# A change to a kernel

A Trainium2 kernel in raw Bass. Each change is traced through the code before it is run; then its result is given, and at the end why.

## The inputs

From the reference program:

~~~python
D_MODEL = 2048
BATCH = 1
SEQ = 256
DEPTH = 2
CHUNK = 64
N_MIXERS = 3
EPS = 1e-6
DA_HEAD_DIM = 128
DA_HEADS = D_MODEL // (2 * DA_HEAD_DIM)
DA_VALUE_DIM = 2 * DA_HEAD_DIM
Q_BLOCK = 128
S5_GROUP = 16
S5_GROUPS = D_MODEL // S5_GROUP
S5_STATE = 64
S5_DT_MIN = 0.001
S5_DT_MAX = 0.1
RET_QK_DIM = 256
RET_HEADS = D_MODEL // RET_QK_DIM
RET_V_DIM = 2 * RET_QK_DIM
ROPE_BASE = 10000.0
D_FF = 4 * D_MODEL
N_A = (DEPTH + N_MIXERS - 1) // N_MIXERS
N_B = (DEPTH + N_MIXERS - 2) // N_MIXERS
N_C = DEPTH // N_MIXERS
F32 = jnp.float32
DEPTH_2 = 1
FOX_HEAD_DIM = 128
FOX_WIDTH = D_MODEL // 2
FOX_HEADS = FOX_WIDTH // FOX_HEAD_DIM
RWKV_HEAD_DIM = 64
RWKV_WIDTH = D_MODEL // 2
RWKV_HEADS = RWKV_WIDTH // RWKV_HEAD_DIM
DECAY_LORA = max(32, int(round(D_MODEL ** 0.5 * 1.8 / 32)) * 32)
AAA_LORA = max(32, int(round(D_MODEL ** 0.5 * 1.8 / 32)) * 32)
RMS_EPS = 1e-6
GN_EPS = 64e-5
L2_EPS = 1e-12
FOX_COLS = sum(FOX_SIZES)
RWKV_COLS = sum(RWKV_SIZES)
def setup_inputs(seed=0):
    out = dict(first_inputs(seed))
    for name, value in second_inputs(seed + 1).items():
        if name != "x":
            out[name + "_2"] = value
    return out
def setup_inputs(seed=0):
    import zlib
    import numpy as np
    out = dict(_drawn_inputs(seed))
    spreads = {}
    factors = {'a_subln': 3.411,
     'b_a_re': 64.0,
     'b_a_im': 30.12,
     'b_log_dt': 36.576,
     'b_b_re': 41.192,
     'b_b_im': 44.288,
     'b_c_re': 42.984,
     'b_c_im': 45.912,
     'fox_forget_bias_2': 21.92,
     'rwkv_w2_2': 4.965,
     'rwkv_a0_2': 5.784,
     'rwkv_r_k_2': 3.746,
     'rwkv_ln_w_2': 4.389,
     'rwkv_ln_b_2': 8.0}
    for name, (base, spread) in spreads.items():
        noise = np.random.default_rng([zlib.crc32(name.encode()), seed]).standard_normal(out[name].shape)
        drawn = base * np.exp(spread * noise) if base else spread * noise
        out[name] = __import__('jax').numpy.asarray(drawn.astype(out[name].dtype))
    for name, factor in factors.items():
        out[name] = (out[name] * factor).astype(out[name].dtype)
    return out
~~~

## The kernel

This version passes the check below. Parts that the changes do not touch are left out, as marked.

~~~python
import math
from contextlib import ExitStack
import concourse.bass as bass
from concourse import mybir
F32 = mybir.dt.float32
F32R = mybir.dt.float32r
U16 = mybir.dt.uint16
ALU = mybir.AluOpType
ACT = mybir.ActivationFunctionType
AX = mybir.AxisListType.X
P = 128
S = 256
MT = S // P
D = 2048
KT = D // P
NW = 512
UK = 2
# ... lines 18 to 37 left out
F_SCALE = F_HD ** -0.5
R_HD = 64
R_HEADS = H1 // R_HD
R_PAIRS = R_HEADS // 2
LORA = 96
LC = F_HEADS + 2 * LORA
GN_EPS = 64e-5
L2_EPS = 1e-12
# ... lines 46 to 51 stand in the diff
S5_PAIRS = S5_GROUPS // 2
TWO_PI_A = 6.28125
TWO_PI_B = 8117.0 / 2 ** 22
TWO_PI_C = 2 * math.pi - TWO_PI_A - TWO_PI_B
ROUND = 1.5 * 2 ** 23
PI_BELOW = 3.1415925
S5_STEPS = 41
S5_PHASES = 35
# ... lines 60 to 85 left out
    def mark(self, sem, ins, *name):
        self.passed += 1
        assert self.value[name] == self.passed, (name, self.passed, self.value[name])
        ins.then_inc(sem, 1)
# ... lines 90 to 124 left out
        sums, turns, probs, scores = n >= 3, 2 <= n <= F_ITEMS + 1, 1 <= n <= F_ITEMS, n < F_ITEMS
# ... lines 126 to 133 left out
def rwkv_steps():
    pe, act, dve = [], [], [("one",)]
    for m in range(MT):
# ... lines 137 to 142 left out
        dve += [("kkh", m), ("rh", m), ("bh", m), ("kh", m), ("bt", m), ("kt", m)]
        dve += [("zz", i) for i in range(MT)] * (m == 0)
    ends = [[("mu", m), ("nm", m), ("yc", m), ("y2", m), ("vs", m), ("bv", m), ("sr", m), ("yn", m), ("yw", m),
# ... lines 146 to 148 left out
    for m in range(MT):
# ... lines 150 to 152 left out
        dve += [(name, m, k) for k in range(2) for name in ("gi", "x0", "xi")] + [("xt", m, k) for k in range(2)]
        for lv in range(1, LEVELS + 2):
            for k in range(2):
                pe += [("G", m, lv, k)] if lv <= LEVELS else []
                pe += [("H", m, lv, k)]
                dve += [("Q", m, lv, k, i) for i in range(2)] if lv <= LEVELS else []
                dve += early[lv] if m and k and lv in early else []
# ... lines 160 to 172 stand in the diff
    return pe, act, dve
def s5_steps():
    pe, act, dve, pool = [], [("p", 0)], [], []
    for k in range(S5_B + 5):
        turns, states = [("u0", k), ("u", k)] * (k < S5_B), [("g", k - 1)] * (1 <= k <= S5_B)
        pe += (states + turns if k < 4 else turns + states) + [("y", k - 4)] * (4 <= k < S5_B + 4)
        pe += [("h", (k - 6) // 2)] * (k >= 6 and k % 2 == 0)
# ... lines 180 to 203 left out
def build(nc, I, out):
    with ExitStack() as ctx:
# ... lines 206 to 214 left out
        def at(region, offset_kib, name, shape, dt=F32):
# ... lines 216 to 259 left out
        FW = at("mix", 16, "FW", [P, S5_HP, 2, 5 * S5_C])
# ... lines 261 to 299 left out
        kr = at("hid", 8, "kr", [P, MT, H1])
        vr = at("hid", 16, "vr", [P, MT, H1])
        zb = at("hid", 24, "zb", [P, MT, H1])
        kkrT = [at("mix", 16 * m, f"kkrT{m}", [P, R_PAIRS, 2, P]) for m in range(MT)]
# ... lines 304 to 313 left out
        bt = [at("mix", 36, "bt0", [P, H1]), at("gain", 4, "bt1", [P, H1])]
        par = at("gain", 0, "par", [P, H1])
        tmp = at("gain", 4, "tmp", [P, H1])
        A4 = [at("xt", 8 + 16 * e, f"A4{e}", [P, 8, 4, TC]) for e in range(2)]
# ... lines 318 to 321 left out
        nU = [at("mix", 32, "nU0", [P, H1]), at("hid", 0, "nU1", [P, H1])]
        nW = at("mix", 40, "nW", [P, H1])
        MM = at("mix", 44, "MM", [P, 2, R_PAIRS, R_HD])
        ST = at("gain", 0, "ST", [P, 2, R_PAIRS, R_HD])
        yy = [at("hid", 4, "yy0", [P, H1]), at("mix", 32, "yy1", [P, H1])]
# ... lines 327 to 353 left out
        lamT = sb("lamT", [P, MT, R_PAIRS, 2])
# ... lines 355 to 373 left out
        RPE, RACT, RDVE = Steps(rpe_names), Steps(ract_names), Steps(rdve_names)
# ... lines 375 to 405 left out
        acc = [[ctx.enter_context(nc.psum_tensor(f"acc{a}{m}", [P, NW], F32)) for m in range(MT)] for a in range(2)]
# ... lines 407 to 481 left out
        shift_mul = sem("shift_mul")
# ... lines 483 to 489 left out
        r_pe, r_act, r_dve = sem("r_pe"), sem("r_act"), sem("r_dve")
# ... lines 491 to 501 left out
        def _(sp):
# ... lines 503 to 524 left out
            def stream_mlp(w1, w2, lead, tail=None):
# ... lines 526 to 533 left out
                for b in range(FB):
# ... lines 535 to 541 left out
                    for v in range(4):
                        for p in range(UNITS):
# ... lines 544 to 548 left out
                            rows = w2[b * D + j * UK * P:b * D + (j + 1) * UK * P, c * NW:(c + 1) * NW]
# ... lines 550 to 593 left out
            for q in range(QT):
                cols = slice(q * NW, (q + 1) * NW)
                sp.dma_start(X[:, :, cols], I["x"][0].rearrange("(m p) n -> p m n", p=P)[:, :, cols]).then_inc(x_in[q], 16)
                if q:
                    sp.dma_start(gain[:, cols], I["norm_mix"][0:1, cols].broadcast_to([P, NW])).then_inc(gain_first[q], 16)
# ... lines 599 to 644 left out
            for j in range(UNITS):
                if j == 5:
                    turn_fox(2)
                rows = w[j * UK * P:(j + 1) * UK * P]
                sp.wait_ge(split_done, c0 * UNITS + j + 1)
                sp.dma_start(raw[:, j % RAW, :, 0:F_HEADS],
                             rows[:, 4 * H1:4 * H1 + F_HEADS].rearrange("(k p) n -> p k n", p=P)).then_inc(raw_in[j % RAW], 16)
                sp.dma_start(raw[:, j % RAW, :, F_HEADS:LC],
                             rows[:, 8 * H1 + F_HEADS:8 * H1 + LC].rearrange("(k p) n -> p k n", p=P)).then_inc(raw_in[j % RAW], 16)
# ... lines 654 to 673 left out
        def _(pool):
# ... lines 675 to 738 left out
            def s5_tables():
# ... lines 740 to 785 left out
                def squared():
                    nonlocal e0, flip
                    new = epow[:, flip]
                    flip = 1 - flip
                    ta, tb = ptmp[:, 0, 0:2 * S5_PAIRS].rearrange("p (c n) -> p c n", c=2), ptmp[:, 1, 0:S5_PAIRS]
# ... lines 791 to 801 left out
                for a in range(2):
                    for lvl in range(3):
                        w = 1 << lvl
                        sh = [P, 2, S5_PAIRS, w]
                        old, new = powr[:, a, :, :, 0:w], powr[:, a, :, :, w:2 * w]
                        by = [e0[:, c].unsqueeze(1).unsqueeze(3).broadcast_to(sh) for c in range(2)]
                        ta, tb = [ptmp[:, c, 0:2 * S5_PAIRS * w].rearrange("p (c n w) -> p c n w", c=2, w=w) for c in range(2)]
# ... lines 809 to 840 left out
                ta, tb = four(tmul[:, 0]), four(tmul[:, 1])
                for i in range(S5_PAIRS // 8):
                    b = i % 2
                    pairs = slice(8 * i, 8 * i + 8)
# ... lines 845 to 852 left out
                    pool.dma_start(r_dram[:, pairs], tmade[:, b]).then_inc(phases_out[b], 16)
                    g, e = i // S5_L, i % S5_L
                    rows = slice(64 * g + 16 * e, 64 * g + 16 * e + 16)
                    src = k_dram.rearrange("h q (a g c) n -> g c (h q a) n", a=4, g=2)[g][:, :, 0:(S5_L - e) * S5_C]
                    pool.dma_start(Tt[rows, :, e * S5_C:], src).then_inc(toep_in, 16)
                    if i == 5:
                        pool.dma_start(gain[:], norms[2].broadcast_to([P, D])).then_inc(gain_in, 16)
                for b in range(2):
                    pool.wait_ge(phases_out[b], 16 * 4)
                for q in range(QT):
                    h, cols = q // 2, slice((q % 2) * NW, (q % 2 + 1) * NW)
                    for m in range(MT):
                        pool.wait_ge(xn_done, MT * (QT * 2 + q) + m + 1)
                        rows = slice(64 * h + 32 * m, 64 * h + 32 * m + 32)
                        for e in range(S5_L):
                            pool.dma_start(U2[rows, e, cols], xn[e:P:S5_L, m, q * NW:(q + 1) * NW]).then_inc(u_in[q], 16)
# ... lines 869 to 940 left out
            def previous_tokens():
                for n in range(8):
# ... lines 943 to 947 left out
                    if n:
                        pool.dma_start(mixmu[:], I["rwkv_shift_mix_2"][:, n * NW:(n + 1) * NW].broadcast_to([P, NW])).then_inc(mixmu_in, 16)
            def delta_parameters():
                def bcast(name, dst, s):
                    pool.dma_start(dst, I[name].broadcast_to([P, H1])).then_inc(s, 16)
# ... lines 953 to 960 left out
                for m in range(MT):
                    if m:
                        pool.wait_ge(r_dve, RDVE["kt", m - 1])
                        bcast("rwkv_k_k_2", par[:], r_par_in)
                    pool.wait_ge(r_dve, RDVE["kk0", m])
                    bcast("rwkv_k_a_2", par[:], r_par_in)
                    pool.wait_ge(r_dve, RDVE["ka", m])
                    pool.dma_start(par[:], I["rwkv_r_k_2"].rearrange("o h n -> o (h n)").broadcast_to([P, H1])).then_inc(r_par_in, 16)
                pool.wait_ge(r_pe, RPE["L", 0])
                bcast("rwkv_ln_w_2", lnw[:], r_ln_in)
                bcast("rwkv_ln_b_2", lnb[:], r_ln_in)
            for n, g in enumerate(norms):
# ... lines 973 to 980 left out
                if n and n != 2:
                    pool.dma_start(gain[:], g.broadcast_to([P, D])).then_inc(gain_in, 16)
                if n == 4:
                    pool.dma_start(gain2[:], I["norm_gain_2"][0:1].broadcast_to([P, D])).then_inc(gain_in, 16)
# ... lines 985 to 997 left out
        def _(pe):
            t = Tally()
            def product(c, fill, par, aH, aL, mid=None, first=None, n=NW, between=None, slots=SLOTS):
                pe.wait_ge(acc_free, fill * 2 + 2)
                for j in range(UNITS):
# ... lines 1003 to 1009 left out
                    for u in range(UK):
                        k = j * UK + u
                        for m in range(MT):
                            rows, bank = slice(m * P, m * P + P), acc[par][m][:, 0:n]
# ... lines 1014 to 1016 left out
                    for u in range(UK):
                        k = j * UK + u
                        for m in range(MT):
                            rows, bank = slice(m * P, m * P + P), acc[par][m][:, 0:n]
# ... lines 1021 to 1060 left out
            def mlp(after=None, tail=False):
# ... lines 1062 to 1065 left out
                def paired(b, after, by_pe):
                    c, fill = b * 8 + (c0 + 4), b * 8 + (f0 + 4)
                    for p, (h, j) in enumerate(PAIRED):
# ... lines 1069 to 1077 left out
                        for u in range(UK):
                            k = j * UK + u
                            for m in range(MT):
                                rows, bank = slice(m * P, m * P + P), acc[h][m][:]
# ... lines 1082 to 1084 left out
                        for u in range(UK):
                            k = j * UK + u
                            for m in range(MT):
                                rows, bank = slice(m * P, m * P + P), acc[h][m][:]
# ... lines 1089 to 1321 left out
            def first_unit(j):
# ... lines 1323 to 1326 left out
                for u in range(UK):
                    k = GLU_FIRST[j] * UK + u
                    for m in range(MT):
                        rows = slice(m * P, m * P + P)
# ... lines 1331 to 1333 left out
                for u in range(UK):
                    k = GLU_FIRST[j] * UK + u
                    for m in range(MT):
                        rows = slice(m * P, m * P + P)
# ... lines 1338 to 1439 left out
            C = [tp[0], tp[1], wk[0], wk[1]]
            C = [b[:].rearrange("p a s -> p (a s)") for b in C]
            B = [acc[0][0], acc[0][1], acc[1][0], acc[1][1]]
            B = [b[:] for b in B] + C
            def wait(name_act=None, name_dve=None):
                if name_act:
                    pe.wait_ge(r_act, RACT[name_act])
                if name_dve:
                    pe.wait_ge(r_dve, RDVE[name_dve])
            def prep_lin(m):
                pe.wait_ge(r_low_in[m], 64)
                wait(name_dve=("one",))
                if m:
                    wait(("T", m - 1, 7))
# ... lines 1454 to 1459 left out
                RPE.mark(r_pe, last, "lin", m)
            def prep_cum(m):
                wait(name_dve=("sgL", m))
                wait(("siga", m))
# ... lines 1464 to 1469 left out
                RPE.mark(r_pe, last, "cum", m)
            def prep_tot(m):
                wait(("E3", m))
                for p in range(R_PAIRS):
                    last = nc.tensor.matmul(C[3][:, 2 * p:2 * p + 2], sg[m][:, p * P:p * P + P], tot[:], start=True, stop=True)
                RPE.mark(r_pe, last, "tot", m)
            def prep_turn(m, part):
                wait(("T", m, 3) if part else ("E3", m))
                pairs = ((kkh[m][:], "kkh"), (rr[:, m], "rh")) if part else ((E1[m][:], "bh"), (E2[m][:], "kh"))
                for i, (src, name) in enumerate(pairs):
                    wait(name_dve=(name, m))
                    for q in range(2):
                        if not part and i and q:
                            wait(("lam", m))
# ... lines 1484 to 1486 left out
                        RPE.mark(r_pe, last, "T", m, 4 * part + 2 * i + q)
# ... lines 1488 to 1508 left out
            pe.wait_ge(r_act, RACT["T", 1, 7])
# ... lines 1510 to 1512 left out
            half = [slice(0, TC), slice(TC, P)]
            quads = [(a, b) for a in range(2) for b in range(2)]
            heads = sorted(range(R_HEADS), key=lambda h: (h % 8, h))
            nat = lambda h: 2 * (h % 8) + h // 8
            head = lambda h: slice(nat(h) * R_HD, (nat(h) + 1) * R_HD)
            place = lambda p, c, lv: half[1 - c] if p % 2 and lv in (2, 4) else half[c]
            for m in range(MT):
                for j in range(4):
# ... lines 1521 to 1527 stand in the diff
                        pe.wait_ge(group_free, t.group + 6)
                    b0 = (0, 2, 6, 4)[j]
                    for pp in range(2):
                        for v in range(2):
                            for e, c in quads:
                                p = 2 * j + pp
                                o = B[b0 + e][half[c], (2 * pp + v) * P:(2 * pp + v + 1) * P]
                                last = nc.tensor.matmul(o, bkT[m][half[e], p, v, half[c]], kkrT[m][half[e], p, :, half[c]],
                                                        start=True, stop=True)
                    RPE.mark(r_pe, last, "A", m, j)
                wait(name_dve=("A", m, 1, 1))
                for p in range(R_PAIRS):
                    for e, c in quads:
                        last = nc.tensor.matmul(B[2 * e][half[c], p * TC:(p + 1) * TC], kkrT[m][half[e], p, 0, half[c]],
                                                bkT[m][half[e], p, 0, half[c]], start=True, stop=True)
                RPE.mark(r_pe, last, "L", m)
                wait(name_dve=("A", m, 3, 1))
                for h in range(R_HEADS):
                    for c in range(2):
                        last = nc.tensor.matmul(B[6 + h // 8][half[c], (h % 8) * TC:(h % 8 + 1) * TC], A4[h // 8][half[c], h % 8, 2],
                                                vr[half[c], m, head(h)], start=True, stop=True)
                RPE.mark(r_pe, last, "AV", m)
                for lv in range(LEVELS + 1):
                    q = QO[m] if lv % 2 else QE
                    for k in range(2):
                        if lv:
                            wait(("H", m, lv, k, 1), ("Q", m, lv, k, 1))
                        else:
                            wait(("AV", m, 1) if k else None, ("xi", m, k))
                        if lv < LEVELS:
                            for p in range(8):
                                cols = slice((p // 2) * TC, (p // 2 + 1) * TC)
                                for c in range(2):
                                    r = place(p, c, lv)
                                    g = XG[k][r, p, 1] if lv else A4[k][r, p, 0]
                                    last = nc.tensor.matmul(B[2 * k + p % 2][place(p, c, lv + 1), cols], g, q[r, 8 * k + p],
                                                            start=True, stop=True)
                            RPE.mark(r_pe, last, "G", m, lv + 1, k)
                        for p in range(8):
                            for c in range(2):
                                r = place(p, c, lv)
                                if 0 < lv < LEVELS - 1:
                                    x, cols = XG[k][r, p], slice((p // 2) * P, (p // 2 + 1) * P)
                                else:
                                    x, cols = XG[k][r, p, 0] if lv else A4[k][r, p, 0], slice((p // 2) * TC, (p // 2 + 1) * TC)
                                last = nc.tensor.matmul(B[4 + 2 * k + p % 2][place(p, c, lv + 1), cols], q[r, 8 * k + p], x,
# ... lines 1574 to 1639 stand in the diff
                pe.wait_ge(mix_done, 2 * c + 2)
                turn_stg(g0 + 2 * c, c % 2)
            for c in range(4):
                for j in range(UNITS):
                    par = j // HALF
                    if j % HALF == 0:
                        pe.wait_ge(acc_free, (f0 + 2 * c + par) * 2 + 2)
                        if par and c:
                            mixed_turn(c - 1)
                        elif par:
                            pe.wait_ge(r_dve, RDVE["ob", 1])
# ... lines 1651 to 1656 left out
                    for u in range(UK):
                        k = j * UK + u
                        for m in range(MT):
                            rows, bank = slice(m * P, m * P + P), acc[par][m][:]
                            nc.tensor.matmul(bank, xH[:, k, rows], wH[:, j % SPLIT, u], start=k % 8 == 0, stop=False)
                            nc.tensor.matmul(bank, xL[:, k, rows], wH[:, j % SPLIT, u], start=False, stop=False)
                    pe.wait_ge(split_done, (c0 + c) * UNITS + (j + 1 + RAW))
                    for u in range(UK):
                        k = j * UK + u
                        for m in range(MT):
                            rows, bank = slice(m * P, m * P + P), acc[par][m][:]
                            last = nc.tensor.matmul(bank, xH[:, k, rows], wL[:, j % SPLIT, u], start=False, stop=k % 8 == 7)
# ... lines 1669 to 1679 left out
            def last_high(j, m):
                for u in range(UK):
                    k, rows = j * UK + u, slice(m * P, m * P + P)
                    nc.tensor.matmul(acc[1][m][:], hH[:, k, rows], wH[:, j % SPLIT, u], start=k == 0, stop=False)
                    nc.tensor.matmul(acc[1][m][:], hL[:, k, rows], wH[:, j % SPLIT, u], start=False, stop=False)
            def last_low(j, m):
                for u in range(UK):
                    k, rows = j * UK + u, slice(m * P, m * P + P)
                    last = nc.tensor.matmul(acc[1][m][:], hH[:, k, rows], wL[:, j % SPLIT, u], start=False, stop=k == KT - 1)
# ... lines 1689 to 1707 left out
        def _(act):
            t = Tally()
            def split(c, half, small=False, units=None):
                for j in units or range(half * HALF, half * HALF + HALF):
# ... lines 1712 to 1715 left out
                    nc.scalar.copy(wH[:, j % SPLIT, :, 0:n], raw[:, j % RAW, :, 0:n]).then_inc(high_done, 1)
# ... lines 1717 to 1761 left out
            def high(n, nh, bank, dst):
                act.wait_ge(group_done, n + 1 - t.missed)
                nc.scalar.copy(dst, tp[bank][:]).then_inc(group_high, 1)
# ... lines 1765 to 1788 left out
            def lead_high(q):
                if q < QT - 1 and t.norm > 1:
                    act.wait_ge(lead_in[q], 16 * (LEADS.index(t.norm - 1) + 1))
                for g in (2 * q, 2 * q + 1):
                    if q < QT - 1 and t.norm > 1:
                        nc.scalar.copy(xH[:, 2 * g:2 * g + 2], xT[:, 2 * g:2 * g + 2]).then_inc(group_high, 1)
# ... lines 1795 to 1814 left out
            def mlp(after=None, ready=added, tail=False):
# ... lines 1816 to 1818 left out
                def block_of(b, after=None, entry=False, tail=False, by_pe=False):
# ... lines 1820 to 1822 left out
                    def turned(c):
                        act.wait_ge(turned_in[c], b * 16 + 16 * (n0 + 1))
                        for g in range(2):
                            two = slice(4 * c + 2 * g, 4 * c + 2 * g + 2)
                            nc.scalar.copy(hH[:, two], hT[:, two]).then_inc(group_high, 1)
                    def halves(c):
# ... lines 1829 to 1831 left out
                        for m in range(MT):
                            act.wait_ge(acc_free, b * 16 + (2 * (f0 + c) + 5 + m))
                            nc.scalar.copy(halved_rows[:, m], halves_of(stg[:, 0, m])).then_inc(halved_first, 1)
# ... lines 1835 to 1885 left out
            act.dma_start(lamv[:], I["a_lambda"].rearrange("o a d -> o (a d)").broadcast_to([P, 4 * DA_HD])).then_inc(lam_in, 16)
            act.dma_start(subg[:], I["a_subln"].broadcast_to([P, DA_VD])).then_inc(lam_in, 16)
# ... lines 1888 to 1904 left out
            def qk_turned(w, kind):
                for g in range(2):
# ... lines 1907 to 1909 left out
                    nc.scalar.copy(dst[:, k:k + 2], tp[g][:]).then_inc(group_free, 1)
# ... lines 1911 to 1929 left out
            def turned_probs(i):
# ... lines 1931 to 1934 left out
                nc.scalar.copy(pT[:, i % 2].rearrange("p k q -> p (k q)")[:, 0:nk], tp[i % 2][:, 0, 0:nk]).then_inc(group_free, 1)
# ... lines 1936 to 2034 left out
            nc.scalar.copy(rs4, tp[0][:, 0, 0:S5_L]).then_inc(rs_in, 1)
# ... lines 2036 to 2078 left out
            for k in range(S5_B + 5):
# ... lines 2080 to 2090 left out
                if k >= 6 and k % 2 == 0:
                    j = (k - 6) // 2
                    act.wait_ge(group_done, n0 + j + 1 - t.missed)
                    nc.scalar.copy(hH[:, j:j + 9:8], acc[1][1][:].rearrange("p (k s) -> p k s", k=2)).then_inc(group_high, 1)
# ... lines 2095 to 2127 left out
            act.dma_start(mixmu[:], I["rwkv_shift_mix_2"][:, 0:NW].broadcast_to([P, NW])).then_inc(f_in, 16)
            act.dma_start(lmu[:], I["rwkv_shift_mix_2"][:, 4 * H1:].broadcast_to([P, 2 * LORA])).then_inc(f_in, 16)
            act.dma_start(fbias[:], I["fox_forget_bias_2"].broadcast_to([P, F_HEADS])).then_inc(f_in, 16)
# ... lines 2131 to 2212 left out
            C = [tp[0], tp[1], wk[0], wk[1]]
            C = [b[:].rearrange("p a s -> p (a s)") for b in C]
            B = [acc[0][0], acc[0][1], acc[1][0], acc[1][1]]
            B = [b[:] for b in B] + C
            halves = [slice(0, NW), slice(NW, H1)]
            def factor(name, dst, bank, m):
                nc.scalar.activation(dst[:, halves[0]], C[bank], ACT.Exp, scale=NEG_DECAY)
                RACT.mark(r_act, nc.scalar.activation(dst[:, halves[1]], C[bank + 1], ACT.Exp, scale=NEG_DECAY), name, m)
            def prep_slot(p):
                if p == 2:
                    RACT.mark(r_act, nc.scalar.copy(decayR[:], decay[:]), "decay")
# ... lines 2224 to 2226 left out
                if s == 1:
                    act.wait_ge(r_pe, RPE["lin", m])
                    if m:
                        act.wait_ge(r_dve, RDVE["zz", 1])
                    nc.scalar.activation(sg[m][:, halves[0]], C[0], ACT.Sigmoid)
                    RACT.mark(r_act, nc.scalar.activation(sg[m][:, halves[1]], C[1], ACT.Sigmoid), "sigw", m)
                    act.wait_ge(r_act, RACT["sigw", m])
                    RACT.mark(r_act, nc.scalar.copy(sgH[m][:], sg[m][:]), "sgH", m)
                    nc.scalar.activation(sa[m][:, halves[0]], C[2], ACT.Sigmoid)
                    RACT.mark(r_act, nc.scalar.activation(sa[m][:, halves[1]], C[3], ACT.Sigmoid), "siga", m)
                    if m == 0:
                        act.wait_ge(shift_out, 17)
                        for i in range(MT):
                            RACT.mark(r_act, nc.scalar.activation(zs[:, i], zb[:, i], ACT.Sigmoid), "sz", i)
                if s == 2:
                    act.wait_ge(r_dve, RDVE["kks", m])
                    RACT.mark(r_act, nc.scalar.activation(rsm[:, 1], rsm[:, 0], ACT.Sqrt), "sqrt", m)
                if s == 3:
                    act.wait_ge(r_dve, RDVE["sum", m, 1])
                    RACT.mark(r_act, nc.scalar.activation(E2[m][:], E1[m][:], ACT.Exp, scale=-NEG_DECAY), "E2", m)
                    RACT.mark(r_act, nc.scalar.activation(E1[m][:], E1[m][:], ACT.Exp, scale=NEG_DECAY), "E1", m)
                    act.wait_ge(r_dve, RDVE["bon", m])
                    factor("E0", bt[m], 0, m)
                    factor("E3", par, 2, m)
                if s == 5:
                    act.wait_ge(r_pe, RPE["tot", m])
                    RACT.mark(r_act, nc.scalar.activation(lamT[:, m].rearrange("p a c -> p (a c)"), C[3][:, 0:2 * R_PAIRS], ACT.Exp), "lam", m)
                if s in (7, 9):
                    if s == 7:
                        act.wait_ge(r_dve, RDVE["bt", m])
                    for i in range(2 * s - 14, 2 * s - 10):
                        dst = (bkT if i < 4 else kkrT)[m][:, 4 * (i % 2):4 * (i % 2) + 4, (i // 2) % 2]
                        act.wait_ge(r_pe, RPE["T", m, i])
                        RACT.mark(r_act, nc.scalar.copy(dst, C[i % 4].rearrange("p (a t) -> p a t", a=4)), "T", m, i)
# ... lines 2261 to 2267 left out
            def end(m):
                act.wait_ge(r_dve, RDVE["vs", m])
                RACT.mark(r_act, nc.scalar.activation(rsm[:, 5], rsm[:, 4], ACT.Sqrt, bias=gn_eps, scale=1.0 / R_HD), "sd", m)
            for m in range(MT):
                act.wait_ge(r_pe, RPE["AV", m])
                for e in range(2):
                    RACT.mark(r_act, nc.scalar.copy(AV[:, 8 * e:8 * e + 8].rearrange("p a s -> p (a s)"), B[6 + e]), "AV", m, e)
                for lv in range(1, LEVELS + 2):
                    for k in range(2):
                        act.wait_ge(r_pe, RPE["H", m, lv, k])
                        for i in range(2):
                            x, b = XG[k].rearrange("p (a i) v t -> p a i v t", i=2)[:, :, i], B[4 + 2 * k + i]
                            if 1 < lv < LEVELS:
                                h = nc.scalar.copy(x.rearrange("p a v t -> p a (v t)"), b.rearrange("p (a w) -> p a w", a=4))
                            else:
                                h = nc.scalar.copy(x[:, :, 1 if lv == 1 else 0], b[:, 0:4 * TC].rearrange("p (a t) -> p a t", a=4))
                            RACT.mark(r_act, h, "H", m, lv, k, i)
                if m:
# ... lines 2286 to 2296 stand in the diff
            for b in range(2):
                act.wait_ge(gate_out[b], 64)
            def load_gates(c):
                if c == 1:
                    act.wait_ge(r_dve, RDVE["lz", 1])
                if c >= 2:
                    act.wait_ge(mix_done, 2 * (c - 1))
# ... lines 2304 to 2345 left out
        def _(dve):
            t = Tally()
            def split(c, half, small=False, units=None):
                for j in units or range(half * HALF, half * HALF + HALF):
# ... lines 2350 to 2564 left out
            def own(*name):
                dve.wait_ge(d_dve, DDVE[name])
# ... lines 2567 to 2661 left out
            def factors():
                dve.wait_ge(s5_act, 4)
                sn, cs, mag = sv[:, 6], sv[:, 10], sv[:, 5]
# ... lines 2665 to 2699 left out
            def phases():
                dve.wait_ge(s5_turn, 1)
                for g in range(2):
                    half = slice(64 * g, 64 * g + 64)
                    src = wk[0][half].rearrange("p a s -> p (a s)")[:, 0:3 * P].rearrange("p (v s g) -> p v s g", v=3, g=2)
                    nc.vector.tensor_copy(srs[half], src[:, :, :, g]).then_inc(s5_back, 1)
            def turned_matrices(b, dst, sign):
                for g in range(2):
                    half = slice(64 * g, 64 * g + 64)
# ... lines 2709 to 2727 left out
            def powers(h, j):
# ... lines 2729 to 2736 left out
                old, new = [[FW[:, :, r, S5_C * i:S5_C * i + S5_C] for r in range(2)] for i in (j, j + 1)]
# ... lines 2738 to 2915 left out
            def shift_mix(n):
# ... lines 2917 to 2923 left out
                nc.vector.tensor_tensor(o, prev[:], stg[:, c % 2], ALU.subtract).then_inc(shift_mul, 1)
                dve.wait_ge(shift_mul, 2 * n + 1)
                if n:
                    dve.wait_ge(mixmu_in, 16 * n)
                nc.vector.tensor_tensor(o, o, mu, ALU.mult).then_inc(shift_mul, 1)
                dve.wait_ge(shift_mul, 2 * n + 2)
# ... lines 2930 to 2977 left out
            C = [tp[0], tp[1], wk[0], wk[1]]
            C = [b[:].rearrange("p a s -> p (a s)") for b in C]
            B = [acc[0][0], acc[0][1], acc[1][0], acc[1][1]]
            B = [b[:] for b in B] + C
# ... lines 2982 to 2984 left out
            eight = lambda b: b.rearrange("p (a t) -> p a t", a=8)
            TT = nc.vector.tensor_tensor
            def step(ins, *name):
                RDVE.mark(r_dve, ins, *name)
            def own(*name):
                dve.wait_ge(r_dve, RDVE[name])
            def normed_keys(m):
                if m:
                    dve.wait_ge(r_pe, RPE["T", m - 1, 7])
                kk = kkh[m]
                dve.wait_ge(r_par_in, 16 * (3 * m + 1))
                step(TT(kk[:], kr[:, m], par[:], ALU.mult), "kk0", m)
# ... lines 2997 to 3000 left out
            def decays_low(m):
                dve.wait_ge(r_act, RACT["sgH", m])
                step(TT(sgL[m][:], sg[m][:], sgH[m][:].bitcast(F32), ALU.subtract), "sgL", m)
            def keys_scaled(m):
                kk = kkh[m]
                dve.wait_ge(r_act, RACT["sqrt", m])
# ... lines 3007 to 3011 left out
            def keys_mixed(m):
                dve.wait_ge(r_act, RACT["siga", m])
# ... lines 3014 to 3016 left out
                step(nc.vector.scalar_tensor_tensor(kr[:, m], tmp[:], 1.0, kr[:, m], ALU.add, ALU.mult), "k'", m)
# ... lines 3018 to 3020 left out
            def running(m):
                dve.wait_ge(r_pe, RPE["cum", m])
# ... lines 3023 to 3025 left out
            def bonus(m):
                own("k'", m)
                step(TT(tmp[:], rr[:, m], kr[:, m], ALU.mult), "bo0", m)
# ... lines 3029 to 3033 left out
            def decayed(m):
                dve.wait_ge(r_act, RACT["E3", m])
                step(TT(kkh[m][:], kkh[m][:], bt[m][:], ALU.mult), "kkh", m)
# ... lines 3037 to 3039 left out
            def prep_slot(p):
# ... lines 3041 to 3043 left out
                if p == 10:
                    for i in range(MT):
                        dve.wait_ge(r_act, RACT["sz", i])
# ... lines 3047 to 3061 left out
                if s == 5:
                    own("bh", m)
                    step(TT(E2[m][:], kr[:, m], E2[m][:], ALU.mult), "kh", m)
                if s == 6:
                    own("kkh", m)
                    step(TT(bt[m][:], sa[m][:], par[:], ALU.mult), "bt", m)
                    step(TT(kr[:, m], kr[:, m], par[:], ALU.mult), "kt", m)
            slot_chunks(prep_slot, lambda k: None)
            def low_half(k0, parts=range(4)):
# ... lines 3071 to 3077 stand in the diff
                step(nc.vector.tensor_reduce(rsm[:, 3], hd(y[:]), AX, ALU.add), "mu", m)
                own("mu", m)
                step(nc.vector.tensor_scalar(rsm[:, 3], rsm[:, 3], -1.0 / R_HD, None, ALU.mult), "nm", m)
            def end_centre(m):
                y = yy[m]
                own("nm", m)
                step(TT(hd(y[:]), hd(y[:]), wide(rsm[:, 3]), ALU.add), "yc", m)
            def end_square(m):
                y = yy[m]
# ... lines 3087 to 3091 left out
            def end_gated(m):
                y = yy[m]
                own("vs", m)
                step(TT(hd(y2[:]), hd(vr[:, m]), wide(rsm[:, 8 + m]), ALU.mult), "bv", m)
                dve.wait_ge(r_act, RACT["sd", m])
                step(nc.vector.reciprocal(rsm[:, 7], rsm[:, 5]), "sr", m)
                own("sr", m)
                step(TT(hd(y[:]), hd(y[:]), wide(rsm[:, 7]), ALU.mult), "yn", m)
                dve.wait_ge(r_ln_in, 32)
                own("yn", m)
                step(TT(y[:], y[:], lnw[:], ALU.mult), "yw", m)
                own("yw", m)
                step(TT(y[:], y[:], lnb[:], ALU.add), "yb", m)
                own("yb", m)
# ... lines 3106 to 3115 stand in the diff
            def end_last():
                y = yy[1]
                dve.wait_ge(r_act, RACT["sd", 1])
                step(nc.vector.reciprocal(rsm[:, 7], rsm[:, 5]), "sr", 1)
                own("sr", 1)
                step(TT(hd(y[:]), hd(y[:]), wide(rsm[:, 7]), ALU.mult), "yn", 1)
                own("yn", 1)
                step(TT(y[:], y[:], zb[:, 1], ALU.mult), "yw", 1)
# ... lines 3124 to 3126 left out
            for m in range(MT):
                for j in range(4):
# ... lines 3129 to 3132 left out
                    dve.wait_ge(r_pe, RPE["A", m, j])
                    b0 = (0, 2, 6, 4)[j]
                    for e in range(2):
                        dst = A4[e][:, 2 * j:2 * j + 2].rearrange("p a (v w) t -> p (a v) w t", v=2)
                        step(TT(dst, B[b0 + e].rearrange("p (a w t) -> p a w t", a=4, w=2),
                                mask2[:, :, 0:TC].unsqueeze(1).broadcast_to([P, 4, 2, TC]), ALU.mult), "A", m, j, e)
                dve.wait_ge(r_pe, RPE["L", m])
# ... lines 3140 to 3142 left out
                for k in range(2):
                    h8 = slice(8 * k, 8 * k + 8)
                    own("A", m, 3, k)
                    step(TT(A4[k][:, :, 0], A4[k][:, :, 0], over(eye64[:]), ALU.add), "gi", m, k)
                    step(TT(QE[:, h8], eight(B[2 * k]), over(level[:, 0, 0:TC]), ALU.mult), "x0", m, k)
                    own("x0", m, k)
                    step(TT(QE[:, h8], QE[:, h8], over(eye64[:]), ALU.add), "xi", m, k)
                for k in range(2):
                    own("gi", m, k)
                    step(TT(XG[k][:, :, 0], A4[k][:, :, 0], over(level[:, 1, 0:TC]), ALU.mult), "xt", m, k)
                for lv in range(1, LEVELS + 1):
                    for k in range(2):
                        q = (QO[m] if lv % 2 else QE)[:, 8 * k:8 * k + 8].rearrange("p (a i) t -> p a i t", i=2)
                        by = level[:, lv + 1, 0:TC].unsqueeze(1).broadcast_to([P, 4, TC])
                        dve.wait_ge(r_pe, RPE["G", m, lv, k])
                        for i in range(2):
                            g = B[2 * k + i][:, 0:4 * TC].rearrange("p (a t) -> p a t", a=4)
                            step(TT(q[:, :, i], g, by, ALU.mult), "Q", m, lv, k, i)
                        if m and k and lv > 1:
# ... lines 3162 to 3193 stand in the diff
            end_sums(1)
            end_last()
            low_half(8, range(2))
            split(t.chunk, 1, units=(4,))
            low_half(8, range(2, 4))
            t.high += 4
            t.group += 4
            c0, f0, h0 = t.chunk, t.fill, t.high
# ... lines 3202 to 3274 left out
~~~

## The check

Each version is built for the chip and then run in the instruction-level simulator with its race detector on. The run must end, and the outputs must be finite and agree with the reference within bounds. A version can fail by a data race, a semaphore race, a deadlock, NaN or inf, wrong values, a read of memory that it has not written, or a refusal by the build. The simulator fills memory that was never written with NaN and refuses most reads of bytes that still belong to an earlier tile. The race detector takes semaphore waits and drains, with what follows from them, as order. Queue order serves between TensorE's matmuls and transposes, except in the row-tile case below; on another engine it does not order a compute instruction's write after an earlier compute instruction's read, whatever the distance. It also counts as data races, when nothing orders them, two engines on one PSUM bank and 32-partition quadrant, reads included; two matmuls from different row tiles of one tiling mode into one bank and quadrant; and two Pool instructions in which different Q7 cores both read or both write the same 16 partitions, the cores being counted from each operand's start partition. A wait on an engine's compute instruction covers its earlier compute instructions. Most reads of SBUF or PSUM bytes last written under another tensor's name are refused, padding included.

## Change 1, to the kernel above

~~~diff
--- before.py
+++ after.py
@@ -46,6 +46,8 @@
 NEG_DECAY = -math.exp(-0.5)
 TC = 64
 LEVELS = 5
+ENTERED = [(1,), (0, 1)]
+MOVED = [1, 0]
 S5_C = 16
 S5_P = 64
 S5_GROUPS = D // S5_C
@@ -160,13 +162,13 @@
                 act += [("H", m, lv, k, i) for i in range(2)]
         if m:
             dve += ends[0][5:]
-        pe += [("U", m), ("W", m), ("M", m), ("R", m), ("N", m), ("Y", m), ("S", m, 0), ("O", m, 0), ("S", m, 1), ("O", m, 1)]
+        pe += [("U", m), ("W", m), ("M", m), ("R", m)]
+        pe += [("S", 1), ("Y", 1)] if m else [("N",), ("Y", 0), ("S", 0)]
+        pe += [("O", m, c) for c in ENTERED[m]]
         act += [("sd", 0)] * m + [(name, m, q) for name in "UW" for q in range(2)]
-        act += [(name, m, q) for name in "MY" for q in range(2)]
-        dve += [("R", m, c) for c in range(2)]
-        dve += [("bv", 1), ("tb", 1), ("tz", 1), ("lz", 1)] * m
-        for c in range(2):
-            dve += [("sl", m, c), ("sn", m, c), ("S", m, c)]
+        act += [("M", m)] + [("Y", m, q) for q in range(2)]
+        dve += [("sl", 1)] * m + [("R", m, c) for c in ENTERED[m]]
+        dve += [("bv", 1), ("tb", 1), ("S", 1), ("tz", 1), ("lz", 1)] if m else [("N",), ("sl", 0), ("S", 0)]
         dve += [("O", m, e) for e in range(2)]
     act += [("sd", 1)]
     dve += ends[1]
@@ -1521,7 +1523,8 @@
                     if m:
                         if j == 2:
                             wait(("Y", m - 1, 1))
-                        wait(name_dve=("O", m - 1, 1) if j == 3 else ("S", m - 1, 1))
+                        if j in (1, 3):
+                            wait(name_dve=("O", m - 1, 1) if j == 3 else ("S", m - 1))
                     elif j == 2:
                         turn_half(fo, range(2, 4))
                     elif j == 3:
@@ -1574,66 +1577,67 @@
                                                         start=True, stop=True)
                         RPE.mark(r_pe, last, "H", m, lv + 1, k)
                 wait(("H", m, LEVELS + 1, 1, 1))
+                moved = MOVED[m]
+                pairs = [(p, e, slice(p * P + 64 * e, p * P + 64 * e + 64)) for p in range(R_PAIRS) for e in range(2)]
+                def passed_on(c, taken):
+                    for i in range(0, len(pairs), 2):
+                        for p, e, cols in pairs[i:i + 2]:
+                            nc.tensor.matmul(B[2 + c][half[e], p * TC:(p + 1) * TC], kr[half[c], m, cols], vr[half[c], m, cols],
+                                             start=True, stop=False)
+                        for p, e, cols in pairs[i:i + 2]:
+                            last = nc.tensor.matmul(B[2 + c][half[e], p * TC:(p + 1) * TC], bt[m][half[c], cols], nW[half[c], cols],
+                                                    start=False, stop=not taken)
+                        for p, e, cols in pairs[i:i + 2] if taken else ():
+                            last = nc.tensor.matmul(B[2 + c][half[e], p * TC:(p + 1) * TC], MM[half[e], c, p], ST[half[e], c, p],
+                                                    start=False, stop=True)
+                    return last
+                def within():
+                    for h in heads:
+                        cols = slice((nat(h) % 8) * TC, (nat(h) % 8 + 1) * TC)
+                        for c in range(2):
+                            nc.tensor.matmul(B[6 + nat(h) // 8][half[c], cols], A4[h // 8][half[c], h % 8, 1], nW[half[c], head(h)],
+                                             start=True, stop=False)
+                        for c in range(2):
+                            last = nc.tensor.matmul(B[6 + nat(h) // 8][half[c], cols], A4[h // 8][half[c], h % 8, 3],
+                                                    vr[half[c], m, head(h)], start=False, stop=True)
+                    RPE.mark(r_pe, last, "Y", m)
                 for name, b0 in (("U", 0), ("W", 2)):
                     for h in heads:
-                        for c in range(2):
+                        for c in ENTERED[m] if name == "U" else range(2):
                             src = kkh[m][half[c], head(h)] if name == "U" else AV[half[c], h]
                             last = nc.tensor.matmul(B[b0 + nat(h) // 8][half[c], (nat(h) % 8) * TC:(nat(h) % 8 + 1) * TC],
                                                     XG[h // 8][half[c], h % 8, 0], src, start=True, stop=True)
                     RPE.mark(r_pe, last, name, m)
                 wait(("U", m, 1))
-                for p in range(R_PAIRS):
-                    for c, e in quads:
-                        cols = slice(p * P + 64 * e, p * P + 64 * e + 64)
-                        last = nc.tensor.matmul(B[c][half[e], p * TC:(p + 1) * TC], nU[m][half[c], cols], bt[m][half[c], cols],
-                                                start=True, stop=True)
+                for p, e, cols in pairs:
+                    last = nc.tensor.matmul(B[moved][half[e], p * TC:(p + 1) * TC], nU[m][half[moved], cols], bt[m][half[moved], cols],
+                                            start=True, stop=True)
                 RPE.mark(r_pe, last, "M", m)
-                for p in range(R_PAIRS):
-                    for c, e in quads:
-                        cols = slice(p * P + 64 * e, p * P + 64 * e + 64)
+                for p, e, cols in pairs:
+                    for c in ENTERED[m]:
                         last = nc.tensor.matmul(B[4 + c][half[e], p * TC:(p + 1) * TC], nU[m][half[c], cols], A4[e][half[c], p, 1],
                                                 start=True, stop=True)
                 RPE.mark(r_pe, last, "R", m)
                 wait(("W", m, 1))
-                for p in range(R_PAIRS):
-                    for c, e in quads:
-                        cols = slice(p * P + 64 * e, p * P + 64 * e + 64)
-                        nc.tensor.matmul(B[2 + c][half[e], p * TC:(p + 1) * TC], kr[half[c], m, cols], vr[half[c], m, cols],
-                                         start=True, stop=False)
-                    for c, e in quads:
-                        cols = slice(p * P + 64 * e, p * P + 64 * e + 64)
-                        last = nc.tensor.matmul(B[2 + c][half[e], p * TC:(p + 1) * TC], bt[m][half[c], cols], nW[half[c], cols],
-                                                start=False, stop=True)
-                RPE.mark(r_pe, last, "N", m)
-                for h in heads:
-                    cols = slice((nat(h) % 8) * TC, (nat(h) % 8 + 1) * TC)
-                    for c in range(2):
-                        nc.tensor.matmul(B[6 + nat(h) // 8][half[c], cols], A4[h // 8][half[c], h % 8, 1], nW[half[c], head(h)],
-                                         start=True, stop=False)
-                    for c in range(2):
-                        last = nc.tensor.matmul(B[6 + nat(h) // 8][half[c], cols], A4[h // 8][half[c], h % 8, 3], vr[half[c], m, head(h)],
-                                                start=False, stop=True)
-                RPE.mark(r_pe, last, "Y", m)
-                for c in range(2):
-                    if c == 0:
-                        wait(("M", m, 1))
-                        if m:
-                            wait(name_dve=("S", m - 1, 1))
-                    else:
-                        wait(name_dve=("S", m, 0))
-                    for p in range(R_PAIRS):
-                        for e in range(2):
-                            last = nc.tensor.matmul(B[c][half[e], p * TC:(p + 1) * TC], MM[half[e], c, p], ST[half[e], c, p],
-                                                    start=True, stop=True)
-                    RPE.mark(r_pe, last, "S", m, c)
-                    wait(name_dve=("R", m, 1))
-                    for p in range(R_PAIRS):
-                        for e in range(2):
-                            last = nc.tensor.matmul(B[4 + e][half[c], p * TC:(p + 1) * TC], kkrT[m][half[e], p, 1, half[c]], ST[half[e], c, p],
-                                                    start=True, stop=True)
+                if m:
+                    wait(("M", 1), ("S", 0))
+                    RPE.mark(r_pe, passed_on(0, True), "S", 1)
+                    within()
+                else:
+                    RPE.mark(r_pe, passed_on(0, False), "N")
+                    within()
+                    wait(("M", 0), ("N",))
+                    RPE.mark(r_pe, passed_on(1, True), "S", 0)
+                wait(name_dve=("R", m, 1))
+                for c in ENTERED[m]:
+                    if m and c:
+                        wait(name_dve=("S", 1))
+                    for p, e, cols in pairs:
+                        last = nc.tensor.matmul(B[4 + e][half[c], p * TC:(p + 1) * TC], kkrT[m][half[e], p, 1, half[c]], ST[half[e], c, p],
+                                                start=True, stop=True)
                     RPE.mark(r_pe, last, "O", m, c)
             t.group += 4
-            pe.wait_ge(r_dve, RDVE["S", 1, 1])
+            pe.wait_ge(r_dve, RDVE["S", 1])
             pe.wait_ge(group_free, t.group + 2)
             c0, f0, g0 = t.chunk, t.fill, t.group + 4
             def mixed_turn(c):
@@ -2286,11 +2290,11 @@
                     end(m - 1)
                 for name, dst, b0 in (("U", nU[m], 0), ("W", nW, 2)):
                     act.wait_ge(r_pe, RPE[name, m])
+                    rows = slice(TC, P) if name == "U" and m == 0 else slice(0, P)
                     for q in range(2):
-                        RACT.mark(r_act, nc.scalar.mul(dst[:, q * NW:(q + 1) * NW], B[b0 + q], -1.0), name, m, q)
+                        RACT.mark(r_act, nc.scalar.mul(dst[rows, q * NW:(q + 1) * NW], B[b0 + q][rows], -1.0), name, m, q)
                 act.wait_ge(r_pe, RPE["M", m])
-                for c in range(2):
-                    RACT.mark(r_act, nc.scalar.copy(MM[:, c].rearrange("p a s -> p (a s)"), B[c]), "M", m, c)
+                RACT.mark(r_act, nc.scalar.copy(MM[:, MOVED[m]].rearrange("p a s -> p (a s)"), B[MOVED[m]]), "M", m)
                 act.wait_ge(r_pe, RPE["Y", m])
                 for q in range(2):
                     RACT.mark(r_act, nc.scalar.copy(yy[m][:, q * NW:(q + 1) * NW], B[6 + q]), "Y", m, q)
@@ -3071,7 +3075,6 @@
                 for g in parts:
                     low(t.high + g, g % 2, xH[:, k0 + 2 * g:k0 + 2 * g + 2], xL[:, k0 + 2 * g:k0 + 2 * g + 2])
             own("kt", 1)
-            nc.vector.memset(ST[:, 0], 0.0).then_inc(shift_mul, 1)
             def end_mean(m):
                 y = yy[m]
                 own("O", m, 1)
@@ -3106,10 +3109,11 @@
                 step(TT(y[:], y[:], y2[:], ALU.add), "yv", m)
                 own("yv", m)
                 step(TT(zb[:, m], zb[:, m], y[:], ALU.mult), "ob", m)
-            def gate_ahead():
+            def bias_ahead():
                 step(TT(hd(y2[:]), hd(vr[:, 1]), wide(rsm[:, 9]), ALU.mult), "bv", 1)
                 own("bv", 1)
                 step(TT(y2[:], y2[:], lnb[:], ALU.add), "tb", 1)
+            def gate_ahead():
                 own("tb", 1)
                 step(TT(y2[:], y2[:], zb[:, 1], ALU.mult), "tz", 1)
                 step(TT(zb[:, 1], zb[:, 1], lnw[:], ALU.mult), "lz", 1)
@@ -3162,32 +3166,32 @@
                             (end_mean, end_centre, end_square, end_sums)[lv - 2](0)
                 if m:
                     end_gated(0)
+                    dve.wait_ge(r_pe, RPE["O", 0, 1])
+                    step(TT(ST[:, 1], ST[:, 0], lamT[:, 1, :, 0:1].broadcast_to([P, R_PAIRS, R_HD]), ALU.mult), "sl", 1)
                 dve.wait_ge(r_pe, RPE["R", m])
-                for c in range(2):
+                for c in ENTERED[m]:
                     dst = kkrT[m][:, :, 1, c * TC:(c + 1) * TC]
                     step(TT(dst, dst, eight(B[4 + c]), ALU.add), "R", m, c)
                 if m:
+                    bias_ahead()
+                    dve.wait_ge(r_pe, RPE["S", 1])
+                    own("sl", 1)
+                    step(TT(ST[:, 1], ST[:, 1], eight(B[2]), ALU.add), "S", 1)
                     gate_ahead()
-                for c in range(2):
-                    new = ST[:, 1 - c]
-                    if c:
-                        own("S", m, 0)
-                    if c or m:
-                        dve.wait_ge(r_pe, RPE["O", m, 0] if c else RPE["O", m - 1, 1])
-                    else:
-                        dve.wait_ge(shift_mul, 17)
-                    step(TT(new, ST[:, c], lamT[:, m, :, c:c + 1].broadcast_to([P, R_PAIRS, R_HD]), ALU.mult), "sl", m, c)
-                    dve.wait_ge(r_pe, RPE["N", m])
-                    own("sl", m, c)
-                    step(TT(new, new, eight(B[2 + c]), ALU.add), "sn", m, c)
-                    dve.wait_ge(r_pe, RPE["S", m, c])
-                    own("sn", m, c)
-                    step(TT(new, new, eight(B[c]), ALU.add), "S", m, c)
+                else:
+                    dve.wait_ge(r_pe, RPE["N",])
+                    step(nc.vector.tensor_copy(ST[:, 1], eight(B[2])), "N")
+                    own("N")
+                    step(TT(ST[:, 0], ST[:, 1], lamT[:, 0, :, 1:2].broadcast_to([P, R_PAIRS, R_HD]), ALU.mult), "sl", 0)
+                    dve.wait_ge(r_pe, RPE["S", 0])
+                    own("sl", 0)
+                    step(TT(ST[:, 0], ST[:, 0], eight(B[3]), ALU.add), "S", 0)
                 dve.wait_ge(r_pe, RPE["O", m, 1])
                 dve.wait_ge(r_act, RACT["Y", m, 1])
+                rows = slice(0, P) if m else slice(TC, P)
                 for e in range(2):
-                    dst = yy[m][:].rearrange("p (a e s) -> p a e s", e=2, s=R_HD)[:, :, e]
-                    step(TT(dst, dst, eight(B[4 + e]), ALU.add), "O", m, e)
+                    dst = yy[m][rows].rearrange("p (a e s) -> p a e s", e=2, s=R_HD)[:, :, e]
+                    step(TT(dst, dst, eight(B[4 + e][rows]), ALU.add), "O", m, e)
             end_mean(1)
             end_centre(1)
             end_square(1)
~~~

### Trace

1. Hunks in order.
 - Constants `ENTERED` and `MOVED`.
 - `rwkv_steps`: new PE/ACT/DVE step lists. `N` and `S` lose their chunk index, and the `sn` steps go.
 - PE `A` loop: for m=1 the DVE wait remains only at j=1 (S) and j=3 (O).
 - PE body: U for entered chunks only, and M into bank B[moved] only. R is limited to entered chunks. `passed_on` gathers kr·vr, bt·nW and optionally MM·ST in B[2+c]. `within` is the old Y. O runs for entered chunks.
 - PE tail waits on `("S", 1)`.
 - ACT: U copies half the rows when m=0, and one M copy remains.
 - DVE: the memset of ST[:, 0] is gone.
 - DVE: `bias_ahead` is split from `gate_ahead`.
 - DVE: new state chain in ST, and O on rows 64..127 when m=0.

2. Step lists against marks.
 - PE, m=0: listed U, W, M, R, N, Y 0, S 0, O 0 1. The code marks U, W, M, R, `passed_on(0, False)` N, `within` Y, `passed_on(1, True)` S, and O with c=1.
 - PE, m=1: listed U, W, M, R, S 1, Y 1, O 1 0, O 1 1; the code is the same.
 - ACT: U 0/1, W 0/1, M, Y 0/1 match.
 - DVE, m=0: R(0,1), N, sl 0, S 0, O 0/1 match.
 - DVE, m=1: sl 1, R(1,0), R(1,1), bv, tb, S 1, tz, lz, O match.
 - `own("N")` forms the key ("N",), which is the listed one. The marks agree.

3. Is the algebra kept? The state before the first chunk is zero.
 - Old chunk 0 gave 0·lam + B[2] + MM·0, which is B[2]. New: `tensor_copy(ST[:, 1], eight(B[2]))`.
 - Chunk 1 of m=0: ST[:,0] = ST[:,1]·lamT[0,·,1] + B[3], where B[3] holds kr·vr + bt·nW + MM[1]·ST[1]; MOVED[0]=1 fills MM[:,1].
 - Chunk 0 of m=1: ST[:,1] = ST[:,0]·lamT[1,·,0] + B[2], with MOVED[1]=0. The last chunk's outgoing state was never used by an O.
 - The values are the intended ones.

4. Is anything unwritten read?
 - ST[:,1] is filled whole by N before S 0 reads it on PE, through `wait(("M", 0), ("N",))`. ST[:,0] is filled by sl 0 and S 0 before m=1 reads it.
 - nU[0] rows 0..63 are not written, but M and R at m=0 read only half[1].
 - B[4+e] rows 64..127 are written by O 0 1, and DVE reads `rows = slice(TC, P)`.
 - MM[:,1] is copied at m=0 and MM[:,0] at m=1, each before use. No such read appears.

5. Do the dropped waits in the A loop expose a bank?
 - m=1, j=0 writes B[0] and B[1]. Their last readers were ACT's U copies (PE waited on U 0 1) and ACT's M copy (PE waited on M 0 before S 0). Closed.
 - j=1 writes B[2] and B[3] and waits on DVE S 0, which follows N. j=2 writes B[6] and B[7] and waits on Y 0 1. j=3 writes B[4] and B[5] and waits on O 0 1. All covered.

6. Do the ST writes meet PE reads?
 - sl 0 writes ST[:,0] at m=0, where nothing has read it. PE S 0 reads ST[:,1].
 - sl 1 writes ST[:,1] after `dve.wait_ge(r_pe, RPE["O", 0, 1])`, the last m=0 reader. At m=1, S 1 and O 1 0 read ST[:,0], which is no longer changed. O 1 1 waits for DVE S 1. Closed.

7. What are the PE row tiles in `passed_on`? The row tile follows the operands' start partition, the column tile the output's. Take m=0, `passed_on(1, True)`, first group p=0, e=0 and 1, all 64×64:
 - kr[half[1]] · vr[half[1]]: SBUF rows 64..127, into B[3][half[0]] and B[3][half[1]].
 - bt[0][half[1]] · nW[half[1]]: rows 64..127, into the same two outputs.
 - MM[half[0],1,0] · ST[half[0],1,0]: rows 0..63, into B[3][half[0]], columns 0..63.
 - MM[half[1],1,0] · ST[half[1],1,0]: rows 64..127, into B[3][half[1]].
 For e=0, row tile 64 writes bank B[3] on partitions 0..63, then row tile 0 accumulates into the same bytes.

8. Does anything order these two writes? The only waits precede the whole call: `wait(("M", 0), ("N",))`. Inside `passed_on` there is no wait, and the only mark is on the last matmul. The groups follow one another, so p=1's kr from row tile 64 comes right after p=0's MM from row tile 0. The middle group p=4 and the last p=7 repeat the pattern at columns 256..319 and 448..511. Queue order does not serve across row tiles of one tiling mode in one bank and quadrant under the check. The Trainium skill's PSUM page states that two TensorE writes from different row tiles of one tiling mode into one bank and quadrant raise the collision, or give silently wrong sums for narrow outputs. Nothing closes this.

9. Could the removed code have had the same crossing?
 - Old N wrote B[2+c] only from row tile c. Old S wrote MM·ST into B[c], from row tile e, after ACT had read M out of it. The sum was made by DVE through `sn` and `S`. Banks were kept apart.
 - R uses B[4+c] from tile c, and O writes B[4+e] from tile e after `wait(name_dve=("R", m, 1))`.
 - In the solve, `place` changes partitions for odd p, in a bank of their own, so each quadrant still has one row tile per level.
 - Only `passed_on` with `taken` mixes them.

10. The m=1 call, `passed_on(0, True)`, crosses for e=1: kr and bt from rows 0..63 into B[2][half[1]], then MM and ST from rows 64..127 into it. Same fault, mirrored.

11. `start` flags: each group's kr clears bits in its own bank and quadrants, then bt and MM add with start=False. The next group's clear comes after the previous group's sums are meant to be complete. In program order the numbers are right; only the overlap is at fault.

12. Weighing: names, values, ST hazards and bank reuse hold. The unordered accumulation from two row tiles into B[3] partitions 0..63 is in the instruction stream on every schedule. It is met at S 0, before any output of this part. The forecast is a data race reported between TensorE matmuls on one PSUM bank and quadrant.

Verdict before the run: it fails with a data race (chance of passing: 6 in 100).

### Result

The version failed with a data race.

~~~text
PsumBankConflict: PSUM bank conflict (core 0): PE WRITE(acc11) and the earlier PE WRITE(acc11) both use PSUM bank 3, partitions 0-31, and nothing orders them: the earlier instruction is PE instruction #12952 and engine PE is only synchronized with PE instructions through #12885. PSUM collision: two Tensor Engine matmuls from different row tiles (stationary operands at SBUF partitions 64 and 0, tiling mode 64x64) write the same PSUM bank quadrant (partitions 0-63 and 0-63) without ordering. The PE array runs different row tiles of one tiling mode concurrently; on trn2 this is NRT error 1004 (PSUM_COLLISION) at 4 or more fp32 columns per matmul and silently wrong sums at 1-2 columns.
Prior Instruction I-18204 :  PE Matmult out=[dt.float32@acc11_set:[[512, 64], [1, 64]]] in=[dt.float32@nW_156_set+65536:[[1024, 64], [1, 64]], dt.float32@bt0_142_set+65536:[[1024, 64], [1, 64]]] start_tensor_calc=False stop_tensor_calc=False tile_size=(64, 64) tile_position=(64, 0) 
Current Instruction I-18206 :  PE Matmult out=[dt.float32@acc11_set:[[512, 64], [1, 64]]] in=[dt.float32@ST_158_set+512:[[1024, 64], [1, 64]], dt.float32@MM_157_set+512:[[1024, 64], [1, 64]]] start_tensor_calc=False stop_tensor_calc=True tile_size=(64, 64) tile_position=(0, 0) 
~~~

## Trying a fix

Steps 7 and 8 found it: acc11 is B[3] in `passed_on(1, True)`, prior I-18204 is the nW/bt0 product at tile (64, 0), current I-18206 the MM/ST product at (0, 0). A repair must give MM·ST its own bank, at m=1 too (step 10).

~~~diff
--- before.py
+++ after.py
@@ -169,5 +169,5 @@
         act += [("M", m)] + [("Y", m, q) for q in range(2)]
         dve += [("sl", 1)] * m + [("R", m, c) for c in ENTERED[m]]
-        dve += [("bv", 1), ("tb", 1), ("S", 1), ("tz", 1), ("lz", 1)] if m else [("N",), ("sl", 0), ("S", 0)]
+        dve += [("bv", 1), ("tb", 1), ("sn", 1), ("S", 1), ("tz", 1), ("lz", 1)] if m else [("N",), ("sl", 0), ("sn", 0), ("S", 0)]
         dve += [("O", m, e) for e in range(2)]
     act += [("sd", 1)]
@@ -1524,5 +1524,5 @@
                         if j == 2:
                             wait(("Y", m - 1, 1))
-                        if j in (1, 3):
+                        if j in (0, 3):
                             wait(name_dve=("O", m - 1, 1) if j == 3 else ("S", m - 1))
                     elif j == 2:
@@ -1587,8 +1587,8 @@
                         for p, e, cols in pairs[i:i + 2]:
                             last = nc.tensor.matmul(B[2 + c][half[e], p * TC:(p + 1) * TC], bt[m][half[c], cols], nW[half[c], cols],
-                                                    start=False, stop=not taken)
-                        for p, e, cols in pairs[i:i + 2] if taken else ():
-                            last = nc.tensor.matmul(B[2 + c][half[e], p * TC:(p + 1) * TC], MM[half[e], c, p], ST[half[e], c, p],
                                                     start=False, stop=True)
+                    for p, e, cols in pairs if taken else ():
+                        last = nc.tensor.matmul(B[c][half[e], p * TC:(p + 1) * TC], MM[half[e], c, p], ST[half[e], c, p],
+                                                start=True, stop=True)
                     return last
                 def within():
@@ -3177,5 +3177,7 @@
                     dve.wait_ge(r_pe, RPE["S", 1])
                     own("sl", 1)
-                    step(TT(ST[:, 1], ST[:, 1], eight(B[2]), ALU.add), "S", 1)
+                    step(TT(ST[:, 1], ST[:, 1], eight(B[2]), ALU.add), "sn", 1)
+                    own("sn", 1)
+                    step(TT(ST[:, 1], ST[:, 1], eight(B[0]), ALU.add), "S", 1)
                     gate_ahead()
                 else:
@@ -3186,5 +3188,7 @@
                     dve.wait_ge(r_pe, RPE["S", 0])
                     own("sl", 0)
-                    step(TT(ST[:, 0], ST[:, 0], eight(B[3]), ALU.add), "S", 0)
+                    step(TT(ST[:, 0], ST[:, 0], eight(B[3]), ALU.add), "sn", 0)
+                    own("sn", 0)
+                    step(TT(ST[:, 0], ST[:, 0], eight(B[1]), ALU.add), "S", 0)
                 dve.wait_ge(r_pe, RPE["O", m, 1])
                 dve.wait_ge(r_act, RACT["Y", m, 1])
~~~

B[2 + c] is now written by row tile c alone, and each half of B[c] by row tile e after the wait for ACT's M copy. The new risk is DVE's read of B[1], which the next A at j=0 overwrites; the wait on S 0 moves to j=0 and still precedes j=1. The tail already waits on S 1. The `sn` marks stand in the list in code order. What remains is a later fault hidden by the first. Chance of passing: 86 in 100.

The patched version passed the check.

The pass confirms that separate banks for the products of `passed_on` and the state term clear the race; the patched version was not run on a chip. It cures the fault but gives up the single-bank sum and, through the wait at j=0, A's overlap with S 0's adds. That hunk was not tested alone. The try's "must give MM·ST its own bank" is too strict: a semaphore wait at each crossing between the row tiles would order the writes as well, in one bank. The forecast's "written by row tile c alone" holds only within `passed_on`: W also writes B[2] and B[3], from both row tiles, in separate quadrants.

## Why change 1 failed

The deciding rule, in the message and on the Trainium skill's PSUM page, is that matmuls from different row tiles of one mode may not write one bank and quadrant unordered. Before the change the banks kept them apart: N went to B[2 + c], S to B[c] after ACT's copy, and DVE added both. A chip would be harmed: the page measured error 1004 at 4 or more columns, and these outputs have 64.

The trace in hindsight. Steps 7 and 8 decided it.

Step 8 has one false phrase: "p=1's kr from row tile 64 comes right after p=0's MM from row tile 0". The MM product of e=1, from row tile 64, stands between them. The crossing remains, since no wait separates them. Step 1 is false in saying that `N` loses its chunk index: the old PE step was `("N", m)` and had none, so it loses `m`, and of the two only `S` loses a chunk index. Nothing later rests on either.

The mirrored m=1 call of step 10 is the same fault in the printed code; the failing run stopped before it. The patched version removes it too.

Step 5 was right about j=0 for change 1. In the patched version DVE's S 0 also reads B[1], so j=0 needs the wait on it. The half-row reads of step 4 stand as they were, and the pass settles doubts about them for the simulator only.

To carry over. When a matmul term is folded into an existing PSUM accumulation group, compare the start partitions of its SBUF operands with those of the group's other terms. If matmuls of one tiling mode write one bank and quadrant from different row tiles, queue order does not order them, whether or not they belong to one accumulation group. Separate banks, or a semaphore wait between them, keep them apart.
